# A change to a kernel

A Trainium2 kernel in Tile. Each change is traced through the code before it is run; then its result is given, and at the end why.

## The inputs

From the reference program:

~~~python
D_MODEL = 1024
BATCH = 1
SEQ = 1024
DEPTH = 1
DEC_BATCH = 1
DEC_SEQ = 64
PAST_LEN = 512
CHUNK = 64
N_HEADS_A = 16
N_KV_A = 4
HEAD_DIM_A = 64
GROUP_A = N_HEADS_A // N_KV_A
WINDOW = 128
WINDOW_CHUNKS = WINDOW // CHUNK
BAND = (WINDOW_CHUNKS + 1) * CHUNK
ROT_DIM = HEAD_DIM_A // 4
ROPE_THETA = 500000.0
WIDTH_A = N_HEADS_A * HEAD_DIM_A
KV_WIDTH_A = N_KV_A * HEAD_DIM_A
N_HEADS_B = 8
HEAD_DK_B = 128
HEAD_DV_B = 128
CONV_W = 4
QK_WIDTH_B = N_HEADS_B * HEAD_DK_B
WIDTH_B = N_HEADS_B * HEAD_DV_B
CONV_CH = 2 * QK_WIDTH_B + WIDTH_B
SPLITS = (WIDTH_A, KV_WIDTH_A, KV_WIDTH_A, WIDTH_A, CONV_CH, N_HEADS_B, N_HEADS_B, WIDTH_B, D_MODEL, D_MODEL)
D_IN = sum(SPLITS)
ALPHA = (2.0 * DEPTH) ** 0.25
BETA_INIT = (8.0 * DEPTH) ** -0.25
LN_EPS = 1e-5
RMS_EPS = 1e-6
L2_EPS = 1e-6
NEG_INF = -1e30
kernel_name = "hybrid_swa_sink_gated_deltanet_stream_step"
_first_inputs = setup_inputs
_narrow_inputs = setup_inputs
~~~

The reference program's inputs, by name, type and shape:

~~~text
x_prompt: float32 [1, 1024, 1024]
x_sample: float32 [1, 64, 1024]
cache_attn_k: float32 [1, 128, 4, 64]
cache_attn_v: float32 [1, 128, 4, 64]
state_conv: float32 [1, 3, 3072]
state_delta: float32 [1, 8, 128, 128]
w_in: float32 [1024, 8720]
attn_sinks: float32 [16]
conv_w: float32 [4, 3072]
a_log: float32 [8]
dt_bias: float32 [8]
delta_norm_w: float32 [128]
w_o_attn: float32 [1024, 1024]
w_o_delta: float32 [1024, 1024]
w_out: float32 [1024, 1024]
ln_g: float32 [1024]
ln_b: float32 [1024]
~~~

## The kernel

This version passes the check below. Parts that the changes do not touch are left out, as marked.

~~~python
# ... lines 1 to 3 stand in the diff
import concourse.bass as bass
import concourse.tile as tile
from concourse import mybir
from concourse.bass_utils import run_bass_kernel_spmd
F32 = mybir.dt.float32
F32R = mybir.dt.float32r
I32 = mybir.dt.int32
U8 = mybir.dt.uint8
AF = mybir.ActivationFunctionType
ALU = mybir.AluOpType
AX = mybir.AxisListType
PSUM = bass.MemoryType.PSUM
DRAM = bass.MemoryType.DRAM
D = 1024
SEQ = 1024
DEC = 64
NT = SEQ + DEC
KT = 8
PAST = 512
CH = 64
NCH = SEQ // CH + 1
NPAIR = 4
# ... lines 26 to 29 left out
GROUPS = ((0, 384), (384, 384), (768, 320))
PBW = 6 * NT
KW = SEQ + 128 + DEC
# ... lines 33 to 38 stand in the diff
        self.nc, self.tc, self.I, self.O = nc, tc, I, O
        self.n = 0
        self.hp = 0
        self.wn = 0
    def nm(self, s):
        self.n += 1
        return f"{s}_{self.n}"
    @contextmanager
    def urgent(self):
        tc = self.tc
        p = tc.cur_priority
        tc.cur_priority = self.hp
        yield
        self.hp = tc.cur_priority
        tc.cur_priority = p
    def t(self, pool, shape, tag, dt=F32, bufs=None):
        kw = {} if bufs is None else {"bufs": bufs}
        return pool.tile(shape, dt, tag=tag, name=self.nm(tag), **kw)
    def ps(self, shape=(128, 512)):
        return self.bgp.tile([128, 512], F32, tag="bg", name=self.nm("bg"), bufs=5)
    def pjt(self):
        return self.pjp.tile([128, 512], F32, tag="pj", name=self.nm("pj"), bufs=3)
# ... lines 61 to 63 left out
    def rsqrt(self, out, a, tag, w):
# ... lines 65 to 70 left out
        nc.vector.tensor_scalar(out.bitcast(I32), ti, -1.0, float(0x5F3759DF), ALU.mult, ALU.add)
        for _ in range(3):
            nc.vector.tensor_tensor(tf, out, out, ALU.mult)
# ... lines 74 to 80 stand in the diff
            raw = self.t(self.wp, [128, KT, 128], "wraw", bufs=2)
            hi = self.t(self.wp, [128, KT, 128], "whi", F32R, bufs=2)
            lo = self.t(self.wp, [128, KT, 128], "wlo", F32R, bufs=2)
            for i in range(parts):
                k = slice(i * KT // parts, (i + 1) * KT // parts)
                nc.sync.dma_start(raw[:, k], self.I["w_tiles"][self.wn][:, k])
                self.split(hi[:, k], lo[:, k], raw[:, k])
            self.wn += 1
        return hi, lo
# ... lines 90 to 97 stand in the diff
        if edge:
            for g, (a, n) in enumerate(GROUPS):
# ... lines 100 to 106 stand in the diff
        else:
# ... lines 108 to 114 stand in the diff
        raw = self.t(self.pl, [128, KT, NT], "pl")
        self.ring = [self.t(self.rp, [128, 2, NT], "ring", F32R) for _ in range(KT)]
        self.w0 = []
        for g, (a, n) in enumerate(GROUPS):
            if g < 2:
                self.w0.append(self.weights(4 if g == 0 else 2))
            step = 1 if g == 0 else 2
            with self.urgent():
                for i, k in enumerate(range(0, KT, step)):
                    q = nc.scalar if i % 2 == 0 else nc.sync
                    q.dma_start(raw[:, k : k + step, a : a + n], self.I["xT"][k : k + step, :, a : a + n].rearrange("k p n -> p k n"))
                for kt in range(KT):
                    xk = self.ring[kt]
                    self.split(xk[:, 0, a : a + n], xk[:, 1, a : a + n], raw[:, kt, a : a + n])
# ... lines 129 to 134 stand in the diff
            with self.urgent():
                xk = self.t(self.rp, [128, 2, NT], "ring", F32R)
                self.split(xk[:, 0, :], xk[:, 1, :], raw[kt])
            new.append(xk)
        self.ring = new
    def consts(self):
        nc, I = self.nc, self.I
        cf = self.t(self.cp, [128, 2 * 128 + 2 * 64], "cf")
        nc.scalar.dma_start(cf, I["cf"])
        c = lambda i: cf[:, i * 128 : (i + 1) * 128]
        self.ident, self.stru2 = c(0), c(1)
        c = lambda i: cf[:, 256 + i * 64 : 256 + (i + 1) * 64]
        self.cmask, self.id64 = (c(i) for i in range(2))
# ... lines 148 to 160 left out
        self.ncv = self.t(self.cp, [128, 24, 2, 3], "ncv")
    def vab(self):
        nc, I = self.nc, self.I
        wt = self.t(self.pl, [128, 2, KT, 272], "pl", F32R)
        hi, lo = wt[:, 0], wt[:, 1]
        for k in (0, 4):
            wr = self.t(self.wp, [128, 4, 272], "wraw", bufs=2)
            nc.sync.dma_start(wr, I["w_vab"][k : k + 4].rearrange("k p c -> p k c"))
            self.split(hi[:, k : k + 4], lo[:, k : k + 4], wr)
        cg = []
        for i in range(2):
# ... lines 172 to 178 stand in the diff
        for t in range(9):
            m = 128 if t < 8 else 64
            ps = self.pjt()
            o = ps[:m, :272]
            for kt in range(KT):
                xh, xl = (self.ring[kt][:, s, t * 128 : t * 128 + m] for s in (0, 1))
                self.mm(o, xh, hi[:, kt], kt == 0, False)
                self.mm(o, xl, hi[:, kt], False, False)
# ... lines 187 to 192 stand in the diff
        gb = self.t(self.tiny, [128, 18, 8], "gb")
        g4 = gb.rearrange("p (t two) c -> p t two c", two=2)
        nc.vector.tensor_copy(g4[0:64, :, 0, :], abt[0:64, :, 0:8])
        nc.vector.tensor_copy(g4[64:128, :, 0, :], sw[64:128, :, 8:16])
        nc.vector.tensor_copy(g4[0:64, :, 1, :], sw[0:64, :, 0:8])
        nc.vector.tensor_copy(g4[64:128, :, 1, :], abt[64:128, :, 8:16])
        gbr = gb.rearrange("p c k -> p k c")
        W = [128, 4, NCH]
# ... lines 201 to 204 left out
        nc.scalar.activation(ex, aa, AF.Exp, scale=-1.0)
# ... lines 206 to 208 left out
        nc.scalar.activation(ea, self.alog, AF.Exp)
        nc.vector.tensor_scalar(ea, ea, -1.0, None, ALU.mult)
        nc.vector.tensor_tensor(g, g, ea[:, :, None].to_broadcast(W), ALU.mult)
        self.g = g
        be = self.t(self.cp, W, "beta")
        nc.scalar.activation(be, gbr[:, 4:8, :NCH], AF.Exp, scale=-1.0)
        nc.vector.tensor_scalar(be, be, 1.0, None, ALU.add)
# ... lines 216 to 221 stand in the diff
            self.mm(ps[:, i * cols : (i + 1) * cols], m, gf)
        dec = self.t(self.cp, [128, 4, 4, NCH], "dec")
        nc.scalar.activation(dec.rearrange("p a b c -> p (a b c)"), ps[:, : 4 * cols], AF.Exp)
        self.egc, self.kd, egl0, egl1 = (dec[:, i] for i in range(4))
        self.egl = (egl0, egl1)
        self.negc = self.t(self.cp, W, "negc")
        nc.vector.tensor_scalar(self.negc, self.egc, -1.0, None, ALU.mult)
    def rope(self, ps, a, n, dst):
        nc = self.nc
        raw, sh = (self.t(self.rq, [128, 384], s, bufs=2) for s in ("rraw", "rsh"))
# ... lines 232 to 240 left out
    def branch_a_keys(self):
        nc, I = self.nc, self.I
# ... lines 243 to 245 left out
        nc.scalar.dma_start(self.cv, I["cache_v"])
        self.rqp = rq = self.tc.tile_pool(name="rq", bufs=1)
        self.rq = rq.__enter__()
        cs = self.t(self.rq, [128, 2, NT], "cs")
        nc.scalar.dma_start(cs, I["rope"])
        self.cosT, self.sinT = cs[:, 0], cs[:, 1]
        for g, (a, n) in enumerate(GROUPS):
# ... lines 253 to 272 stand in the diff
            def ev(g, a, n, ps):
# ... lines 274 to 280 stand in the diff
        nc.sync.dma_start(self.O["o_nvs"][0:64], self.cv[64:128, :])
        nc.sync.dma_start(self.O["o_nvs"][64:128], self.V[0:64, 8, :])
    def gate_project(self, dst):
        nc = self.nc
        for t in range(8):
            def ev(g, a, n, ps):
# ... lines 287 to 294 stand in the diff
        if cp == 8:
            spans = [(0, SEQ, 0, SEQ, 192)]
        elif cp == 0:
            spans = [(0, 0, 128, 0, 64), (1, 64, 64, 0, 128)]
        else:
            c = 2 * cp
            spans = [(0, c * 64, 0, (c - 2) * 64, 192), (1, c * 64 + 64, 0, (c - 1) * 64, 192)]
        nb = len(spans)
# ... lines 303 to 318 left out
        ns = self.nsink[:, g, :, None].to_broadcast([128, 2, nb])
        nc.vector.scalar_tensor_tensor(nm[:, :, :nb], mx[:, :, :nb], -0.125, ns, ALU.mult, ALU.min)
        nc.vector.tensor_tensor(es[:, :, :nb], nm[:, :, :nb], ns, ALU.subtract)
        nc.scalar.activation(es[:, :, :nb], es[:, :, :nb], AF.Exp)
        P = self.t(self.at, [128, 2, 384], "P", bufs=2)
        for u in range(2):
            for b, qc, off, k0, nk in spans:
                lo, w = b * 192 + off, nk
# ... lines 327 to 352 stand in the diff
        if cp == 8:
            terms = [[(self.cv[:, vs], r(0, full)), (self.V[lw, 8, vs], r(1, lw))]]
        elif cp == 0:
            terms = [[(self.V[lw, 0, vs], r(1, lw))], [(self.V[:, 0, vs], r(2, full))]]
        else:
            terms = [
                [(self.V[:, cp - 1, vs], r(0, full)), (self.V[lw, cp, vs], r(1, lw))],
                [(self.V[:, cp, vs], r(2, full)), (self.V[up, cp - 1, vs], r(1, up))],
# ... lines 361 to 385 stand in the diff
                prev = [None]
                def ev(g, a, n, ps, s=s, h=h, ct=ct, prev=prev):
                    pre = self.t(self.bp, [128, 390], "pre", bufs=2)
                    if g == 0:
                        nc.gpsimd.memset(pre[:, 0:3], 0.0)
                    else:
                        nc.gpsimd.tensor_copy(pre[:, 0:3], prev[0][:, 384:387])
                    if g < 2:
                        nc.scalar.activation(pre[:, 3 : 3 + n], ps, AF.Copy)
                        w = n
                    else:
                        nc.scalar.activation(pre[:, 3:259], ps[:, :256], AF.Copy)
                        nc.gpsimd.tensor_copy(pre[:, 259:262], self.sconv[:, ct, :])
                        nc.scalar.activation(pre[:, 262:326], ps[:, 256:320], AF.Copy)
                        w = 323
                        nc.gpsimd.tensor_copy(self.ncv[:, ct, 0, :], pre[:, 256:259])
                        nc.gpsimd.tensor_copy(self.ncv[:, ct, 1, :], pre[:, 323:326])
                    acc = self.t(self.bp, [128, 384], "acc", bufs=2)
                    th = self.t(self.mp, [128, 384], "gt", bufs=3)
                    cw = lambda j: self.convw[:, ct, j : j + 1]
                    nc.scalar.activation(acc[:, :w], pre[:, 0:w], AF.Copy, scale=cw(0))
                    for j in range(1, 4):
                        nc.vector.scalar_tensor_tensor(acc[:, :w], pre[:, j : j + w], cw(j), acc[:, :w], ALU.mult, ALU.add)
                    nc.scalar.activation(th[:, :w], acc[:, :w], AF.Tanh, scale=0.5)
                    for i, m in ((0, n),) if g < 2 else ((0, 256), (259, 64)):
                        c = (a + (i and 256)) // CH
                        o = qkv[:, s, c : c + m // CH, h, :]
# ... lines 413 to 420 stand in the diff
            def ev(g, a, n, ps):
                th = self.t(self.mp, [128, 384], "gt", bufs=3)
# ... lines 423 to 449 stand in the diff
        nc.vector.tensor_tensor(d["MT"][:, cs], pv[:, :, 1, :], dt[:, :n], ALU.mult)
    def blocks(self, p, d):
        nc = self.nc
        MT = d["MT"]
        W = [128, NCH]
        rk, F, nF, nk = (self.t(self.bp, W, s, bufs=2) for s in ("rk", "F", "nF", "nk"))
        ss = d["ss"]
        nc.vector.tensor_scalar(ss, ss, 4 * L2_EPS, None, ALU.add)
# ... lines 458 to 483 left out
        for i in range(1, 16):
            t = tmp[:, :, :i, :i]
            nc.vector.tensor_tensor(t, T[:, :, :i, :i].rearrange("p b j c -> p b c j"),
                                    mu[:, i, :, None, :i].to_broadcast([128, 2, i, i]), ALU.mult)
            nc.vector.tensor_reduce(T[:, :, i, :i], t, AX.X, ALU.add)
        for nm, pat in (("XC", "p b i j -> p j b i"), ("UC", "p b i j -> p i b j")):
            a, o = w2(), self.t(self.bp, [128, 512], nm, bufs=1)
# ... lines 491 to 497 stand in the diff
        q2, k2, v2 = (qkv[:, s] for s in range(3))
        MT = d["MT"]
        X, V, Y = (self.t(self.bp, [128, 4, 32], s, bufs=2) for s in ("X", "V", "Y"))
        U = self.t(self.bp, [128, 4, 64], "U", bufs=2)
        Q = [slice(32 * k, 32 * k + 32) for k in range(4)]
        def spread(dst, src, m, w):
            S = [128, n, 2, w]
            nc.gpsimd.tensor_tensor(dst[:, :n].rearrange("p c (b j) -> p c b j", j=w), src[:, :, None, :].to_broadcast(S),
                                    m[:, None, :, None].to_broadcast(S), ALU.mult)
        def mul(l, r, quads=(0, 1, 2, 3), shift=0):
            ps = self.ps()
            for i in range(n):
# ... lines 510 to 550 stand in the diff
            ks = self.ps()
            for h in range(2):
                self.mm(ks[HS[h], 0:128], k2[:, c, h], S[:, h, :])
            for h in range(2):
                self.mm(ks[HS[h], 128:256], q2[:, c, h], S[:, h, :])
            R = self.t(self.bp, [128, 128], "R", bufs=2)
# ... lines 557 to 562 stand in the diff
        for h in range(2):
# ... lines 564 to 569 stand in the diff
            self.mm(kv[:, 0:128], e["kd"][HS[h], i, :], vn[HS[h], :])
            if S is None:
                nc.vector.tensor_copy(Sn[:, h], kv[:, 0:128])
            else:
                nc.vector.scalar_tensor_tensor(Sn[:, h], S[:, h], self.egl[h][:, p, c : c + 1], kv[:, 0:128], ALU.mult, ALU.add)
        pv = self.ps()
        for h in range(2):
            self.mm(pv[HS[h], 0:128], d["P"][HS[h], c, :], vn[HS[h], :])
        o = q2[:, c].rearrange("p h t -> p (h t)")
        pvv = pv[:, 0:128]
        if S is None:
            nc.vector.tensor_copy(o, pvv)
        else:
# ... lines 583 to 608 stand in the diff
        self.rsqrt(rq, ssq, "r17", NCH)
        nc.vector.tensor_scalar(rq, rq, 128.0 ** -0.5, None, ALU.mult)
        nc.vector.tensor_tensor(sso, sso, rq, ALU.mult)
        nc.vector.scalar_tensor_tensor(sso, sso, 1.0 / 128, rq, ALU.mult, ALU.mult)
        nc.vector.tensor_scalar(sso, sso, RMS_EPS, None, ALU.add)
# ... lines 614 to 634 stand in the diff
            def ev(g, a, n, ps):
                tg = self.t(self.mp, [128, 384], "gt", bufs=3)
# ... lines 637 to 643 stand in the diff
        self.wo = self.t(self.pl, [128, KT, D], "pl", F32R), self.t(self.fp, [128, KT, D], "wolo", F32R)
        for t in range(8):
            def ev(g, a, n, ps):
                tg = self.t(self.mp, [128, 384], "gt", bufs=3)
                ha = self.t(self.fp, [128, 384], "ha", bufs=2)
                nc.sync.dma_start(ha[:, :n], self.hA[t, :, a : a + n])
                nc.sync.dma_start(tg[:, :n], self.gB[t, :, a : a + n])
                nc.vector.scalar_tensor_tensor(tg[:, :n], tg[:, :n], 1.0, ps, ALU.add, ALU.mult)
                nc.vector.tensor_tensor(self.h[:, t, a : a + n], ha[:, :n], tg[:, :n], ALU.add)
            if t:
                for kt in (t - 1,) if t < 7 else (6, 7):
                    with self.urgent():
# ... lines 656 to 662 stand in the diff
        new = []
        for kt in range(KT):
            with self.urgent():
                xk = self.t(self.rp, [128, 2, NT], "ring", F32R)
                for a, n in ((0, NT),) if kt < KT - 1 else GROUPS:
                    self.split(xk[:, 0, a : a + n], xk[:, 1, a : a + n], self.h[:, kt, a : a + n])
            new.append(xk)
        lng = self.t(self.pl, [128, 2, D], "pl")
        nc.sync.dma_start(lng, I["ln"])
        for t in range(9):
# ... lines 673 to 679 left out
            pss = [self.ps() if first else self.pjt() for _ in range(2)]
            order = [(kt, hf) for kt in range(KT) for hf in range(2)] if first else [(kt, hf) for hf in range(2) for kt in range(KT)]
            for kt, hf in order:
                cs = slice(hf * 512, hf * 512 + 512)
# ... lines 684 to 688 left out
                if kt == KT - 1:
                    nc.vector.scalar_tensor_tensor(r[:m, cs], ps[:m], 0.25 / ALPHA, x[:m, cs], ALU.mult, ALU.add)
                    nc.vector.bn_stats(st[:m, hf], r[:m, cs])
            nc.vector.bn_aggr(mv[:m], st[:m].rearrange("p a b -> p (a b)"))
            va, rs = (self.t(self.tiny, [128, 1], s, bufs=2) for s in ("va", "rs"))
            nc.vector.tensor_scalar(va[:m], mv[:m, 1:2], LN_EPS / ALPHA ** 2, None, ALU.add)
            self.rsqrt(rs[:m], va[:m], "rl", 1)
# ... lines 696 to 701 stand in the diff
            pool = lambda name, **kw: es.enter_context(tc.tile_pool(name=name, bufs=1, **kw))
            self.cp = pool("cp")
            self.tiny = pool("tiny")
            self.rp = es.enter_context(tc.tile_pool(name="rp", bufs=8))
            self.wp = pool("wp")
# ... lines 707 to 709 left out
            self.prodA, self.prodB, self.gA, self.gB, self.zsd, self.hA = (
                dp.tile([8, 128, NT], F32, tag=s, name=s) for s in ("prodA", "prodB", "gA_d", "gB_d", "zs_d", "hA_d"))
            self.hp = tc.cur_priority
            tc.cur_priority = self.hp + 1_000_000
            with tc.tile_pool(name="mp", bufs=1) as self.mp:
                with tc.tile_pool(name="pla", bufs=2) as self.pl:
                    self.load_x()
# ... lines 717 to 758 stand in the diff
    "o_nkp": (128, 2, 128),
    "o_nks": (128, 2, 128),
    "o_nvp": (128, 256),
    "o_nvs": (128, 256),
    "o_nc": (128, 24, 2, 3),
    "o_nd": (2, 8, 128, 128),
# ... lines 765 to 767 left out
    for gp in range(2):
# ... lines 769 to 771 left out
def tables():
# ... lines 773 to 785 left out
    same = (i[:, None] // 64) == (i[None, :] // 64)
    f = lambda a: np.asarray(a, np.float32)
    ident = np.eye(128, dtype=np.float32)
    swap = f(i[:, None] == (i[None, :] + 64) % 128)
    tri2 = f(same & (i[:, None] <= i[None, :]))
    stru2 = f(same & (i[:, None] > i[None, :]))
    onelo = f(np.broadcast_to(i[:, None] < 64, (128, 128)))
    onehi = f(np.broadcast_to(i[:, None] >= 64, (128, 128)))
    p, j = (i % 64)[:, None], np.arange(64)[None, :]
    cmask, id64 = f(j >= p), f(p == j)
    cf = np.concatenate([ident, stru2, cmask, id64], axis=1)
    cg = np.concatenate([swap, tri2, onelo, onehi], axis=1)
# ... lines 798 to 801 left out
def kernel(x_prompt, x_sample, cache_attn_k, cache_attn_v, state_conv, state_delta, w_in, attn_sinks, conv_w,
# ... lines 803 to 817 left out
    tiles = [lay(w[:, np.concatenate(cols)], len(cols))]
    tiles.append(lay(a(w_o_attn)[np.concatenate(qc)], 8))
    tiles.append(lay(a(w_o_delta), 8))
    ev, od = np.arange(0, 8, 2), np.arange(1, 8, 2)
    vab = np.concatenate([1280 + np.arange(256), 5632 + ev, 5640 + ev, 5632 + od, 5640 + od])
    rope, cf, cg, masks = tables()
# ... lines 824 to 848 left out
    I = {k: nc.dram_tensor(k, v.shape, mybir.dt.from_np(v.dtype), kind="ExternalInput").ap() for k, v in ins.items()}
    O = {k: nc.dram_tensor(k, s, F32, kind="ExternalOutput").ap() for k, s in OUTS.items()}
# ... lines 851 to 854 left out
    nk = lambda v: c(v.reshape(2, 64, 2, 128).transpose(3, 2, 0, 1)).reshape(1, 128, 4, 64)
# ... lines 856 to 859 left out
~~~

## The check

Each version is built for the chip and then run in the instruction-level simulator with its race detector on. The run must end, and the outputs must be finite and agree with the reference within bounds. A version can fail by a data race, a semaphore race, a deadlock, NaN or inf, wrong values, a read of memory that it has not written, or a refusal by the build. The simulator fills memory that was never written with NaN and refuses most reads of bytes that still belong to an earlier tile. Tile gives a tile its slot at its first write; tiles of one tag take their slots in the order in which the code first writes them, while other ready work may be reordered; a deadlock over slots is found when the kernel is built. The race detector takes semaphore waits and drains, with what follows from them, as order. Queue order serves between TensorE's matmuls and transposes, except in the row-tile case below; on another engine it does not order a compute instruction's write after an earlier compute instruction's read, whatever the distance. It also counts as data races, when nothing orders them, two engines on one PSUM bank and 32-partition quadrant, reads included; two matmuls from different row tiles of one tiling mode into one bank and quadrant; and two Pool instructions in which different Q7 cores both read or both write the same 16 partitions, the cores being counted from each operand's start partition. A wait on an engine's compute instruction covers its earlier compute instructions. Most reads of SBUF or PSUM bytes last written under another tensor's name are refused, padding included.

## Change 1, to the kernel above

~~~diff
--- before.py
+++ after.py
@@ -1,3 +1,4 @@
+import itertools
 from contextlib import ExitStack, contextmanager
 import numpy as np
 import concourse.bacc as bacc
@@ -33,6 +34,11 @@
 NTILE_W = 2 + 8 + 8 + 8 + 8 + 32 + 16
 SWAPMASK = [i + 8 if i < 8 else i - 8 if i < 16 else i for i in range(32)]
 HS = (slice(0, 64), slice(64, 128))
+SHORT = 2200
+BLOCKS = 60000
+NORM = 8000
+STEP = (1800, 1600, 2200)
+PROD = 4000
 CGROUPS = ((0, 4), (4, 4), (8, 4), (12, 4), (16, 1))
 class Build:
     def __init__(self, nc, tc, I, O):
@@ -74,7 +80,31 @@
             nc.vector.scalar_tensor_tensor(tf, tf, -0.5, a, ALU.mult, ALU.mult)
             nc.vector.scalar_tensor_tensor(out, tf, 1.5, out, ALU.add, ALU.mult)
     def mm(self, o, l, r, start=True, stop=True):
-        self.nc.tensor.matmul(o, l, r, start=start, stop=stop)
+        self.tc.keep_in_program_order(self.nc.tensor.matmul(o, l, r, start=start, stop=stop))
+    def tr(self, o, x):
+        self.tc.keep_in_program_order(self.nc.tensor.transpose(o, x, self.ident))
+    def weave(self, chain, fill, scale=1.0):
+        tc = self.tc
+        need = 0
+        base = tc.cur_priority
+        lead, rest = base, base + 400_000
+        for want in chain:
+            lead = tc.cur_priority
+            tc.cur_priority = rest
+            need += want * scale
+            while need > 0:
+                n = next(fill, None)
+                if n is None:
+                    need = 0
+                else:
+                    need -= n
+            rest = tc.cur_priority
+            tc.cur_priority = lead
+        tc.cur_priority = rest
+    @staticmethod
+    def drain(work):
+        for _ in work:
+            pass
     def weights(self, parts=1):
         nc = self.nc
         with self.urgent():
@@ -90,8 +120,11 @@
     def mm3(self, ps, hi, lo, kt, a, n, first, last):
         xk = self.ring[kt]
         self.mm(ps, hi[:, kt, :], xk[:, 0, a : a + n], first, False)
+        yield n
         self.mm(ps, hi[:, kt, :], xk[:, 1, a : a + n], False, False)
+        yield n
         self.mm(ps, lo[:, kt, :], xk[:, 0, a : a + n], False, last)
+        yield n
     def project(self, evac, edge=False, w=None):
         hi, lo = w or self.weights()
         pss = [None] * 3
@@ -100,7 +133,7 @@
                 pss[g] = self.pjt()
             for kt in range(KT):
                 for g, (a, n) in enumerate(GROUPS):
-                    self.mm3(pss[g][:, :n], hi, lo, kt, a, n, kt == 0, kt == KT - 1)
+                    yield from self.mm3(pss[g][:, :n], hi, lo, kt, a, n, kt == 0, kt == KT - 1)
             with self.urgent():
                 for g, (a, n) in enumerate(GROUPS):
                     evac(g, a, n, pss[g][:, :n])
@@ -108,7 +141,7 @@
             for g, (a, n) in enumerate(GROUPS):
                 ps = self.pjt()
                 for kt in range(KT):
-                    self.mm3(ps[:, :n], hi, lo, kt, a, n, kt == 0, kt == KT - 1)
+                    yield from self.mm3(ps[:, :n], hi, lo, kt, a, n, kt == 0, kt == KT - 1)
                 evac(g, a, n, ps[:, :n])
     def load_x(self):
         nc = self.nc
@@ -129,6 +162,16 @@
     def fetch(self, src, raw, order=range(KT)):
         for kt in order:
             self.nc.sync.dma_start(raw[kt], src[kt])
+    def refill(self, raw, src):
+        self.fetch(src, raw, range(len(raw)))
+        w = self.weights()
+        raw = list(raw)
+        while len(raw) < KT:
+            raw.append(self.t(self.wp, [128, NT], "wraw", bufs=2))
+            with self.urgent():
+                self.fetch(src, raw, (len(raw) - 1,))
+        self.reload(raw)
+        return w
     def reload(self, raw):
         new = []
         for kt in range(KT):
@@ -172,7 +215,6 @@
             c = self.t(self.mp, [128, 256], "gt", bufs=3)
             nc.scalar.dma_start(c, I["cg"][:, i * 256 : (i + 1) * 256])
             cg += [c[:, :128], c[:, 128:]]
-        swap, tri2, onelo, onehi = cg
         self.V = self.t(self.ap, [128, 9, 256], "V")
         abt = self.t(self.tiny, [128, 9, 16], "abt")
         nc.vector.memset(abt, 0.0)
@@ -187,6 +229,10 @@
                 self.mm(o, xh, lo[:, kt], False, kt == KT - 1)
             nc.scalar.activation(self.V[:m, t, :], ps[:m, :256], AF.Copy)
             nc.scalar.activation(abt[:m, t, :], ps[:m, 256:272], AF.Copy)
+        return abt, cg
+    def gates(self, abt, cg):
+        nc = self.nc
+        swap, tri2, onelo, onehi = cg
         sw = self.ps()
         self.mm(sw[:, :144], swap, abt.rearrange("p t c -> p (t c)"))
         sw = sw[:, :144].rearrange("p (t c) -> p t c", c=16)
@@ -216,6 +262,7 @@
         nc.vector.reciprocal(be, be)
         self.beta = be
         gf = g.rearrange("p a c -> p (a c)")
+        yield 18 * 384
         ps = self.ps()
         cols = 4 * NCH
         for i, m in enumerate((tri2, self.stru2, onelo, onehi)):
@@ -253,20 +300,23 @@
             for gp in range(2):
                 ps = self.ps()[:, :n]
                 for kt in range(KT):
-                    self.mm3(ps, *self.w0[gp], kt, a, n, kt == 0, kt == KT - 1)
+                    self.drain(self.mm3(ps, *self.w0[gp], kt, a, n, kt == 0, kt == KT - 1))
                 if g < 2:
                     dst = [(self.kT[:, gp, a : a + n], 0, n)]
                 else:
                     w = SEQ - a
                     dst = [(self.kT[:, gp, a:SEQ], 0, w), (self.kT[:, gp, SEQ + 128 : KW], w, n - w)]
                 self.rope(ps, a, n, dst)
-    def branch_a_project(self):
+    def branch_a_project(self, gates):
         nc = self.nc
         self.q = self.t(self.pl, [128, 4, NCH, 2, CH], "pl")
         for t in range(8):
             def ev(g, a, n, ps):
                 self.rope(ps, a, n, [(self.q[:, t // 2, a // CH : (a + n) // CH, t % 2, :], 0, n)])
-            self.project(ev)
+            work = self.project(ev)
+            if t == 0:
+                self.weave(gates, work)
+            self.drain(work)
         self.rqp.__exit__(None, None, None)
         self.sz = self.t(self.pl, [128, KT, NT], "pl")
         for t in range(8):
@@ -274,7 +324,7 @@
                 th = self.t(self.mp, [128, 384], "gt", bufs=3)
                 nc.scalar.activation(th[:, :n], ps, AF.Tanh, scale=0.5)
                 nc.vector.scalar_tensor_tensor(self.sz[:, t, a : a + n], th[:, :n], 1.0, ps, ALU.add, ALU.mult)
-            self.project(ev)
+            self.drain(self.project(ev))
         nc.sync.dma_start(self.O["o_nkp"], self.kT[:, :, SEQ - 128 : SEQ])
         nc.sync.dma_start(self.O["o_nks"], self.kT[:, :, KW - 128 : KW])
         nc.sync.dma_start(self.O["o_nvp"], self.V[:, 7, :])
@@ -287,8 +337,8 @@
                 th = self.t(self.mp, [128, 384], "gt", bufs=3)
                 nc.scalar.activation(th[:, :n], ps, AF.Tanh, scale=0.5)
                 nc.sync.dma_start(dst[t, :, a : a + n], th[:, :n])
-            self.project(ev)
-    def attend(self, cp, gp, hf, o):
+            yield from self.project(ev)
+    def scores(self, cp, gp, hf):
         nc = self.nc
         g = 2 * gp + hf
         h0 = 64 * hf
@@ -327,26 +377,33 @@
                 nc.scalar.activation(P[:, u, lo : lo + w], sc[u][:, lo : lo + w], AF.Exp, bias=nm[:, u, b : b + 1], scale=0.125, accum_out=sm[:, u, b : b + 1])
         nc.vector.tensor_tensor(sm[:, :, :nb], sm[:, :, :nb], es[:, :, :nb], ALU.add)
         nc.vector.reciprocal(sm[:, :, :nb], sm[:, :, :nb])
-        PT = self.t(self.at, [128, 3, 2, 128], "PT", bufs=2)
         for u in range(2):
             for b, qc, off, k0, nk in spans:
                 lo, w = b * 192 + off, nk
                 nc.vector.tensor_scalar(P[:, u, lo : lo + w], P[:, u, lo : lo + w], sm[:, u, b : b + 1], None, ALU.mult)
+        return P
+    def flip(self, cp, P):
+        nc = self.nc
+        PT = self.t(self.at, [128, 3, 2, 128], "PT", bufs=2)
+        if cp == 0:
+            parts = [(1, 128, 64), (2, 256, 128)]
+        elif cp == 8:
+            parts = [(0, 0, 128), (1, 128, 64)]
+        else:
+            parts = [(0, 0, 128), (1, 128, 128), (2, 256, 128)]
+        for u in range(2):
             ps = self.ps()
-            if cp == 0:
-                parts = [(1, 128, 64), (2, 256, 128)]
-            elif cp == 8:
-                parts = [(0, 0, 128), (1, 128, 64)]
-            else:
-                parts = [(0, 0, 128), (1, 128, 128), (2, 256, 128)]
             for j, c0, w in parts:
-                nc.tensor.transpose(ps[:w, j * 128 : (j + 1) * 128], P[:, u, c0 : c0 + w], self.ident)
+                self.tr(ps[:w, j * 128 : (j + 1) * 128], P[:, u, c0 : c0 + w])
             ev = nc.vector.tensor_copy if u else nc.scalar.copy
-            if nb == 2 and cp > 0:
+            if 0 < cp < 8:
                 ev(PT[:, :, u, :], ps[:, :384].rearrange("p (j m) -> p j m", m=128))
             else:
                 for j, c0, w in parts:
                     ev(PT[:w, j, u, :], ps[:w, j * 128 : (j + 1) * 128])
+        return PT
+    def values(self, cp, gp, hf, PT, o):
+        g = 2 * gp + hf
         vs = slice(g * 64, g * 64 + 64)
         r = lambda j, p: PT[p, j].rearrange("p u m -> p (u m)")
         full, lw, up = slice(0, 128), slice(0, 64), slice(64, 128)
@@ -361,25 +418,33 @@
             ]
         for b, tl in enumerate(terms):
             for i, (l, rr) in enumerate(tl):
-                self.mm(o[b][h0 : h0 + 64, :256], l, rr, i == 0, i == len(tl) - 1)
+                self.mm(o[HS[hf], 256 * b : 256 * b + 256], l, rr, i == 0, i == len(tl) - 1)
     def attention(self):
         nc = self.nc
-        for cp in range(9):
-            for gp in range(2):
-                nb = 1 if cp == 8 else 2
-                o = [self.ps() for _ in range(nb)]
-                for hf in range(2):
-                    self.attend(cp, gp, hf, o)
-                for b in range(nb):
-                    c0 = (2 * cp + b) * 64
-                    s = self.sz[:, 4 * gp : 4 * gp + 4, c0 : c0 + 64]
-                    nc.vector.tensor_tensor(s, o[b][:, :256].rearrange("p (t q) -> p t q", q=64), s, ALU.mult)
-        for t in range(8):
-            nc.sync.dma_start(self.prodA[t], self.sz[:, t, :])
-    def pair_project(self, p):
-        nc = self.nc
-        pb = self.t(self.plb, [128, PBW], "plb")
-        qkv = pb.rearrange("p (s c h t) -> p s c h t", s=3, h=2, t=CH)
+        units = [(cp, gp, hf) for cp in range(9) for gp in range(2) for hf in range(2)]
+        P, PT, o = {}, {}, None
+        for i in range(len(units) + 2):
+            if i > 1:
+                cp, gp, hf = unit = units[i - 2]
+                if hf == 0:
+                    o = self.ps()
+                self.values(cp, gp, hf, PT.pop(unit), o)
+                if hf == 1:
+                    n = 1 if cp == 8 else 2
+                    s = self.sz[:, 4 * gp : 4 * gp + 4, 128 * cp : 128 * cp + 64 * n].rearrange("p t (b q) -> p t b q", q=64)
+                    for b in range(n):
+                        nc.vector.tensor_tensor(s[:, :, b], o[:, 256 * b : 256 * b + 256].rearrange("p (t q) -> p t q", q=64), s[:, :, b], ALU.mult)
+                    if gp == 1 and cp in (3, 7, 8):
+                        lo, hi = {3: (0, 512), 7: (512, 1024), 8: (1024, NT)}[cp]
+                        nc.sync.dma_start(self.prodA[:, :, lo:hi].rearrange("t p n -> p t n"), self.sz[:, :, lo:hi])
+            if 0 < i <= len(units):
+                unit = units[i - 1]
+                PT[unit] = self.flip(unit[0], P.pop(unit))
+            if i < len(units):
+                P[units[i]] = self.scores(*units[i])
+            yield 10100
+    def pair_project(self, p, qkv):
+        nc = self.nc
         for s in range(3):
             for h in range(2):
                 ct = 8 * s + 2 * p + h
@@ -413,8 +478,8 @@
                         v = lambda x: x[:, i : i + m].rearrange("p (c t) -> p c t", t=CH)
                         nc.vector.scalar_tensor_tensor(o, v(th), 1.0, v(acc), ALU.add, ALU.mult)
                     prev[0] = pre
-                self.project(ev)
-        return qkv
+                yield from self.project(ev)
+                self.ready[p] += 1
     def zb_project(self, p):
         nc = self.nc
         for h in range(2):
@@ -423,27 +488,31 @@
                 nc.scalar.activation(th[:, :n], ps, AF.Tanh, scale=0.5)
                 nc.vector.scalar_tensor_tensor(th[:, :n], th[:, :n], 1.0, ps, ALU.add, ALU.mult)
                 nc.sync.dma_start(self.zsd[2 * p + h, :, a : a + n], th[:, :n])
-            self.project(ev, edge=(p == NPAIR - 1 and h == 1))
-    def products(self, p, grp, qkv, d):
+            yield from self.project(ev, edge=(p == NPAIR - 1 and h == 1))
+    def decay(self, p, grp):
+        nc = self.nc
+        c0, n = grp
+        S = [128, n, 64]
+        gm = self.t(self.bp, [128, 4, 64], "w1k", bufs=3)
+        nc.gpsimd.tensor_tensor(gm[:, :n], self.cmask[:, None, :].to_broadcast(S), self.g[:, p, c0 : c0 + n, None].to_broadcast(S), ALU.mult)
+        ps = self.ps()
+        self.mm(ps[:, : n * 64], self.stru2, gm[:, :n].rearrange("p c i -> p (c i)"))
+        dt = self.t(self.bp, [128, 4, 64], "w1k", bufs=3)
+        nc.scalar.activation(dt[:, :n].rearrange("p c i -> p (c i)"), ps[:, : n * 64], AF.Exp)
+        nc.gpsimd.tensor_tensor(dt[:, :n], dt[:, :n], self.cmask[:, None, :].to_broadcast(S), ALU.mult)
+        return dt
+    def products(self, grp, qkv, d, dt):
         nc = self.nc
         c0, n = grp
         cs = slice(c0, c0 + n)
         S = [128, n, 64]
-        k2 = qkv[:, 1]
-        gm = self.t(self.bp, [128, 4, 64], "w1k", bufs=2)
-        nc.vector.tensor_tensor(gm[:, :n], self.cmask[:, None, :].to_broadcast(S), self.g[:, p, cs, None].to_broadcast(S), ALU.mult)
-        ps = self.ps()
-        self.mm(ps[:, : n * 64], self.stru2, gm[:, :n].rearrange("p c i -> p (c i)"))
-        dt = self.t(self.bp, [128, 4, 64], "w1k", bufs=2)
-        nc.scalar.activation(dt[:, :n].rearrange("p c i -> p (c i)"), ps[:, : n * 64], AF.Exp)
-        nc.gpsimd.tensor_tensor(dt[:, :n], dt[:, :n], self.cmask[:, None, :].to_broadcast(S), ALU.mult)
         ps = self.ps()
         for i in range(n):
             c = c0 + i
             for h in range(2):
-                self.mm(ps[HS[h], i * 128 : i * 128 + 128], k2[:, c, h], qkv[:, 0:2, c, h])
+                self.mm(ps[HS[h], i * 128 : i * 128 + 128], qkv[:, 1, c, h], qkv[:, 0:2, c, h])
         pv = ps[:, : n * 128].rearrange("p (c s i) -> p c s i", s=2, i=64)
-        dg = self.t(self.bp, [128, 4, 64], "w1k", bufs=2)
+        dg = self.t(self.bp, [128, 4, 64], "w1k", bufs=3)
         nc.vector.tensor_tensor(dg[:, :n], pv[:, :, 1, :], self.id64[:, None, :].to_broadcast(S), ALU.mult)
         nc.vector.tensor_reduce(d["ss"][:, cs], dg[:, :n], AX.X, ALU.add)
         nc.vector.tensor_tensor(d["P"][:, cs], pv[:, :, 0, :], dt[:, :n], ALU.mult)
@@ -491,7 +560,7 @@
             nc.scalar.activation(a.rearrange("p (x b y) -> p x b y", b=2, y=16), T.rearrange(pat), AF.Copy)
             nc.vector.transpose(o, a)
             d[nm] = o.rearrange("p (j c) -> p c j", c=32)
-    def prep(self, p, grp, qkv, d):
+    def prep(self, p, grp, qkv, d, e):
         nc = self.nc
         c0, n = grp
         cs = slice(c0, c0 + n)
@@ -510,41 +579,45 @@
                 for q in quads:
                     self.mm(ps[Q[q + shift], i * 32 : i * 32 + 32], l(q, i), r[Q[q], i, :])
             return ps[:, : n * 32].rearrange("p (c i) -> p c i", i=32)
+        def turn(t):
+            ps = self.ps()
+            for i in range(n):
+                self.tr(ps[:, i * 128 : (i + 1) * 128], t[:, c0 + i].rearrange("p h t -> p (h t)"))
+            return ps[:, : n * 128].rearrange("p (c d) -> p c d", d=128)
+        B = [128, n, 128]
         spread(X, d["XC"][:, cs], self.m16, 16)
         spread(V, d["UC"][:, cs], self.m16, 16)
+        ps = turn(k2)
+        e["kd"] = self.t(self.bp, [128, 4, 128], "t2k", bufs=4)
+        nc.vector.tensor_tensor(e["kd"][:, :n], ps, self.kd[:, p, cs, None].to_broadcast(B), ALU.mult)
+        yield SHORT
         y = mul(lambda q, i: MT[Q[q], c0 + i, 32 * (q % 2) : 32 * (q % 2) + 32], X)
         nc.scalar.activation(Y[:, :n], y, AF.Copy)
+        yield SHORT
         zu = mul(lambda q, i: Y[Q[q], i, :], V)
         z = mul(lambda q, i: V[Q[q], i, :], Y)
         nc.vector.copy_predicated(X[:, :n], self.masks[:, 0, None, :].to_broadcast([128, n, 32]), z)
         nc.vector.copy_predicated(V[:, :n], self.masks[:, 1, None, :].to_broadcast([128, n, 32]), zu)
+        ps = turn(v2)
+        e["vs"] = self.t(self.bp, [128, 4, 128], "t2k", bufs=4)
+        nc.vector.tensor_tensor(e["vs"][:, :n], ps, d["nk"][:, cs, None].to_broadcast(B), ALU.mult)
+        yield SHORT
         y = mul(lambda q, i: MT[Q[q], c0 + i, 32:64], X, (0, 2), 1)
         spread(U, V[:, :n], self.m32, 32)
         Y = self.t(self.bp, [128, 4, 32], "Y", bufs=2)
         for q in (1, 3):
             nc.scalar.activation(Y[Q[q], :n], y[Q[q]], AF.Copy)
+        yield SHORT
         zu = mul(lambda q, i: Y[Q[q], i, :], V, (1, 3), -1)
         for q in (0, 2):
             nc.vector.tensor_copy(U[Q[q], :n, 32:64], zu[Q[q]])
-        e = {"U": U}
-        def tr(t):
-            ps = self.ps()
-            for i in range(n):
-                nc.tensor.transpose(ps[:, i * 128 : (i + 1) * 128], t[:, c0 + i].rearrange("p h t -> p (h t)"), self.ident)
-            return ps[:, : n * 128].rearrange("p (c d) -> p c d", d=128)
-        B = [128, n, 128]
-        ps = tr(k2)
-        e["kd"] = self.t(self.bp, [128, 4, 128], "t2k", bufs=4)
-        nc.vector.tensor_tensor(e["kd"][:, :n], ps, self.kd[:, p, cs, None].to_broadcast(B), ALU.mult)
-        ps = tr(v2)
-        e["vs"] = self.t(self.bp, [128, 4, 128], "t2k", bufs=4)
-        nc.vector.tensor_tensor(e["vs"][:, :n], ps, d["nk"][:, cs, None].to_broadcast(B), ALU.mult)
-        ps = tr(q2)
+        e["U"] = U
+        ps = turn(q2)
         junk = self.t(self.bp, [128, 128], "junk", bufs=1)
         for i in range(n):
             nc.scalar.activation(junk, ps[:, i], AF.Square, accum_out=d["ssq"][:, c0 + i : c0 + i + 1])
-        return e
-    def step(self, p, c, i, e, qkv, S, d):
+        yield SHORT
+    def step(self, p, c, i, e, qkv, S, d, out):
         nc = self.nc
         q2, k2 = qkv[:, 0], qkv[:, 1]
         if S is not None:
@@ -557,6 +630,7 @@
             nc.vector.scalar_tensor_tensor(R, ks[:, 0:128], self.negc[:, p, c : c + 1], e["vs"][:, i], ALU.mult, ALU.add)
             qs = self.t(self.bp, [128, 128], "qs", bufs=2)
             nc.scalar.activation(qs, ks[:, 128:256], AF.Copy, scale=self.egc[:, p, c : c + 1])
+            yield STEP[0]
         else:
             R = e["vs"][:, i]
         vt = self.ps()
@@ -564,6 +638,7 @@
             self.mm(vt[HS[h], 0:128], e["U"][HS[h], i, :], R[HS[h], :])
         vn = self.t(self.bp, [128, 128], "vn", bufs=2)
         nc.scalar.activation(vn, vt[:, 0:128], AF.Copy, scale=d["F"][:, c : c + 1])
+        yield STEP[1]
         Sn = self.t(self.bp, [128, 2, 128], "S", bufs=3)
         for h in range(2):
             kv = self.ps()
@@ -583,26 +658,44 @@
             nc.vector.tensor_tensor(o, qs, pvv, ALU.add)
         junk = self.t(self.bp, [128, 128], "junk", bufs=1)
         nc.scalar.activation(junk, o, AF.Square, accum_out=d["sso"][:, c : c + 1])
-        return Sn
-    def delta(self, p, qkv):
-        nc = self.nc
-        d = {s: self.t(self.bp, [128, NCH], s, bufs=2) for s in ("ss", "ssq", "sso")}
-        s0 = self.t(self.bp, [128, 2, 128], "S0")
-        nc.sync.dma_start(s0, self.I["state_delta"][2 * p : 2 * p + 2].rearrange("h d e -> d h e"))
+        out.append(Sn)
+        yield STEP[2]
+    def ahead(self, p, qkv, d):
+        nc = self.nc
+        for s in ("ss", "ssq", "sso"):
+            d[s] = self.t(self.bp, [128, NCH], s, bufs=2)
+        d["S0"] = self.t(self.bp, [128, 2, 128], "S0")
+        nc.sync.dma_start(d["S0"], self.I["state_delta"][2 * p : 2 * p + 2].rearrange("h d e -> d h e"))
         for s in ("P", "MT"):
             d[s] = self.t(self.bp, [128, NCH, 64], s, bufs=1)
-        for grp in CGROUPS:
-            self.products(p, grp, qkv, d)
+        dt = self.decay(p, CGROUPS[0])
+        yield PROD
+        for gi, grp in enumerate(CGROUPS):
+            nxt = self.decay(p, CGROUPS[gi + 1]) if gi < 4 else None
+            self.products(grp, qkv, d, dt)
+            dt = nxt
+            yield PROD
         self.blocks(p, d)
-        S = None
-        for gi, grp in enumerate(CGROUPS):
-            e = self.prep(p, grp, qkv, d)
-            if gi == 4:
-                S = s0
-            for i in range(grp[1]):
-                S = self.step(p, grp[0] + i, i, e, qkv, S, d)
+        yield BLOCKS
+    def steps(self, p, qkv, d):
+        nc = self.nc
+        e = {}
+        yield from self.prep(p, CGROUPS[0], qkv, d, e)
+        out = [None]
+        for gi, (c0, n) in enumerate(CGROUPS):
+            nxt = {}
+            side = self.prep(p, CGROUPS[gi + 1], qkv, d, nxt) if gi < 4 else iter(())
+            for i in range(n):
+                S = d["S0"] if gi == 4 else out[-1]
+                for want in self.step(p, c0 + i, i, e, qkv, S, d, out):
+                    next(side, None)
+                    yield want
+            self.drain(side)
+            e = nxt
             if gi >= 3:
-                nc.scalar.dma_start(self.O["o_nd"][gi - 3, 2 * p : 2 * p + 2].rearrange("h d e -> d h e"), S)
+                nc.scalar.dma_start(self.O["o_nd"][gi - 3, 2 * p : 2 * p + 2].rearrange("h d e -> d h e"), out[-1])
+    def norm(self, p, qkv, d):
+        nc = self.nc
         ssq, sso = d["ssq"], d["sso"]
         rq, ro = (self.t(self.bp, [128, NCH], s, bufs=2) for s in ("rq", "ro"))
         nc.vector.tensor_scalar(ssq, ssq, 4 * L2_EPS, None, ALU.add)
@@ -614,21 +707,36 @@
         self.rsqrt(ro, sso, "r17", NCH)
         nc.vector.tensor_tensor(ro, ro, rq, ALU.mult)
         q2 = qkv[:, 0]
+        yield NORM
         for c0, n in CGROUPS:
             on, zs = (self.t(self.bp, [128, 4, 128], "t2k", bufs=4) for _ in range(2))
             zv = zs.rearrange("p c d -> p (c d)")[:, : n * 128].rearrange("p (h m) -> p h m", h=2)
             hc = (slice(2 * p, 2 * p + 2), slice(None), slice(c0 * 64, (c0 + n) * 64))
             nc.scalar.dma_start(zv, self.zsd[hc].rearrange("h p m -> p h m"))
-            ps = self.ps()
             for i in range(n):
                 c = c0 + i
                 nc.vector.tensor_scalar(on[:, i], q2[:, c].rearrange("p h t -> p (h t)"), ro[:, c : c + 1], None, ALU.mult)
-                nc.tensor.transpose(ps[:, i * 128 : (i + 1) * 128], on[:, i], self.ident)
+            yield SHORT
+            ps = self.ps()
+            for i in range(n):
+                self.tr(ps[:, i * 128 : (i + 1) * 128], on[:, i])
             for h in range(2):
                 o = zv[:, h].rearrange("p (c t) -> p c t", t=64)
                 nc.vector.scalar_tensor_tensor(o, ps[:, : n * 128].rearrange("p (c h t) -> p h c t", h=2, t=64)[:, h],
                                                self.dnw, o, ALU.mult, ALU.mult)
             nc.scalar.dma_start(self.prodB[hc].rearrange("h p m -> p h m"), zv)
+            yield SHORT
+    @staticmethod
+    def both(a, b):
+        a, b = iter(a), iter(b)
+        live = [a, b]
+        while live:
+            for g in list(live):
+                w = next(g, None)
+                if w is None:
+                    live.remove(g)
+                else:
+                    yield w
     def out_a(self, w):
         nc = self.nc
         for t in range(8):
@@ -637,7 +745,7 @@
                 nc.sync.dma_start(tg[:, :n], self.gA[t, :, a : a + n])
                 nc.vector.scalar_tensor_tensor(tg[:, :n], tg[:, :n], 1.0, ps, ALU.add, ALU.mult)
                 nc.sync.dma_start(self.hA[t, :, a : a + n], tg[:, :n])
-            self.project(ev, edge=t in (0, 7), w=None if t else w)
+            yield from self.project(ev, edge=t in (0, 7), w=None if t else w)
     def out_b(self, w):
         nc = self.nc
         self.h = self.t(self.pl, [128, KT, NT], "pl")
@@ -656,7 +764,7 @@
                         raw = self.t(self.wp, [128, D], "wraw", bufs=2)
                         nc.sync.dma_start(raw, self.I["w_out"][kt])
                         self.split(self.wo[0][:, kt], self.wo[1][:, kt], raw)
-            self.project(ev, edge=t in (0, 7), w=None if t else w)
+            yield from self.project(ev, edge=t in (0, 7), w=None if t else w)
     def final(self):
         nc, I = self.nc, self.I
         whi, wlo = self.wo
@@ -696,6 +804,21 @@
             nc.vector.scalar_tensor_tensor(r[:m], r[:m], mv[:m, 0:1], lng[:m, 0], ALU.subtract, ALU.mult)
             nc.vector.scalar_tensor_tensor(r[:m], r[:m], rs[:m], lng[:m, 1], ALU.mult, ALU.add)
             nc.sync.dma_start(self.O["o_y"][t * 128 : t * 128 + m], r[:m])
+    def fills(self, qkv):
+        self.ready = [0] * NPAIR
+        for p in range(NPAIR + 1):
+            if p < NPAIR:
+                pb = self.t(self.plb, [128, PBW], "plb")
+                qkv[p] = pb.rearrange("p (s c h t) -> p s c h t", s=3, h=2, t=CH)
+            if p > 0:
+                yield from self.zb_project(p - 1)
+            if p < NPAIR:
+                yield from self.pair_project(p, qkv[p])
+        self.nc.sync.dma_start(self.O["o_nc"], self.ncv)
+        pa = self.t(self.plb, [128, PBW // NT, NT], "plb")
+        self.pa = [pa[:, k] for k in range(PBW // NT)]
+        w = self.refill(self.pa, self.prodA)
+        yield from self.out_a(w)
     def run(self):
         tc = self.tc
         with ExitStack() as es:
@@ -717,42 +840,31 @@
                     self.consts()
                     with tc.tile_pool(name="ap", bufs=1) as self.ap:
                         self.branch_a_keys()
-                        self.vab()
-                        self.branch_a_project()
+                        self.branch_a_project(self.gates(*self.vab()))
+                        gates = itertools.chain(self.gate_project(self.gA), self.gate_project(self.gB))
                         with tc.tile_pool(name="at", bufs=1) as self.at:
-                            self.attention()
-                        self.gate_project(self.gA)
-                        self.gate_project(self.gB)
+                            self.weave(self.attention(), gates)
+                        self.drain(gates)
                 with tc.tile_pool(name="plb", bufs=2) as self.plb:
                     with tc.tile_pool(name="bp", bufs=1) as self.bp:
+                        qkv, D = {}, [{} for _ in range(NPAIR)]
+                        fill = self.fills(qkv)
+                        next(fill)
+                        before = iter(())
                         for p in range(NPAIR):
-                            base = tc.cur_priority
-                            qkv = self.pair_project(p)
-                            if p == NPAIR - 1:
-                                pa = self.t(self.plb, [128, PBW // NT, NT], "plb")
-                                pa = [pa[:, k] for k in range(PBW // NT)]
-                                self.fetch(self.prodA, pa, range(len(pa)))
-                            tc.cur_priority = base + 500_000
-                            self.zb_project(p)
-                            tc.cur_priority = base + 200_000
-                            self.delta(p, qkv)
-                            tc.cur_priority = base + 1_000_000
-                        self.nc.sync.dma_start(self.O["o_nc"], self.ncv)
-                        w = self.weights()
-                        while len(pa) < KT:
-                            pa.append(self.t(self.wp, [128, NT], "wraw", bufs=2))
-                            with self.urgent():
-                                self.fetch(self.prodA, pa, (len(pa) - 1,))
-                        self.reload(pa)
-                        self.out_a(w)
+                            while self.ready[p] < 4:
+                                next(fill)
+                            self.weave(self.both(before, self.ahead(p, qkv[p], D[p])), fill)
+                            while self.ready[p] < 6:
+                                next(fill)
+                            self.weave(self.steps(p, qkv[p], D[p]), fill)
+                            before = self.norm(p, qkv[p], D[p])
+                        self.weave(before, fill)
+                        self.drain(fill)
+                        w = self.refill(self.pa, self.prodB)
                 with tc.tile_pool(name="plc", bufs=2) as self.pl:
-                    w = self.weights()
-                    pb = self.t(self.pl, [128, KT, NT], "pl")
-                    pb = [pb[:, k] for k in range(KT)]
-                    self.fetch(self.prodB, pb)
-                    self.reload(pb)
                     with tc.tile_pool(name="fp", bufs=1) as self.fp:
-                        self.out_b(w)
+                        self.drain(self.out_b(w))
                         self.final()
 OUTS = {
     "o_y": (NT, D),
~~~

### Trace

1. Hunks in order.
- `import itertools`; weave weights `SHORT` to `PROD`.
- `mm` and the new `tr` go through `keep_in_program_order`; `weave` and `drain` are added.
- `mm3` and `project` become generators (tag `pj`, 3 slots).
- `refill`: six views of `pa` (tag `plb`), two `wraw` tiles, `ring`.
- `vab` is split into `vab` and `gates`; `cg` lives in tag `gt` (3 slots).
- `branch_a_project` weaves `gates` with projection t=0.
- `attend` becomes `scores`, `flip`, `values`; `o` becomes one `bg` bank; `prodA` is stored in three DMAs.
- `decay` is split from `products`; `w1k` goes from 2 to 3 slots; `gm` moves to GpSimd.
- `prep`: `turn(k2)` and `turn(v2)` move earlier (`t2k`, 4 slots).
- `delta` becomes `ahead`, `steps`, `norm`.
- `fills` and `run`: projections are interleaved with the delta rule; `plb` has 2 slots; `prodB` is loaded into `pa`.

2. Do the `cg` tiles starve tag `gt`? Both stay live until the last matmuls of `gates`. During `yield 18 * 384` the fill emits 18 matmuls of q projection t=0, group 0. Its `ev` calls `rope`, whose printed lines use `rq` tags. `gates` ends before the first `gt` request in the `sz` loop, so the third slot is not even needed.

3. Attention pipeline. Trip i emits `values(i-2)`, `flip(i-1)`, `scores(i)`. `PT(i-1)` takes the slot of `PT(i-3)`, read by `values` on trip i-1. `P(i)` takes the slot of `P(i-2)`, read by `flip` on trip i-1. Both readers come earlier in TensorE order. Lines 303 to 318, which allocate `sc`, are left out. From an hf=0 trip to the end of the next hf=1 `values`, the `bg` requests are `o`, two for `flip` and, going by `sc[u]`, two scores: five of five. The next request is in the hf=1 `flip`, after the `values` matmuls that let `o` be evacuated.

4. Does the shared bank `o` lose a partial sum? Each group is emitted whole: b=0 in columns 0:256 (start, then stop), then b=1 in 256:512. The Trainium skill, "PSUM — Partial Sum Buffer", says a first matmul clears bits and not data, over the bank and the written quadrants. The group b=0 is complete before b=1 starts, so nothing adds to it afterwards. hf=1 writes partitions 64:128, other quadrants.

5. Do two row tiles of one mode now meet in `o`? For 0<cp<8 the four matmuls into `o[HS[hf]]` are:
- b=0: `V[:, cp-1]` with K=128, then `V[lw, cp]` with `r(1, lw)`, K=64, rows 0:64, M=64.
- b=1: `V[:, cp]` with K=128, then `V[up, cp-1]` with `r(1, up)`, K=64, rows 64:128, M=64.

Before the change `o[0]` and `o[1]` were two `self.ps()` tiles, so the `lw` matmul and the `up` matmul wrote different banks. Now `o[HS[hf], 256 * b : 256 * b + 256]` puts both in one 512-column bank, on the same partitions 64·hf to 64·hf+64. Both are 64×64 tiles, at row positions 0 and 64. The same skill page says different row tiles must not access one bank at once and that software has to synchronise them.

6. What orders the two? They are two instructions apart in the TensorE queue, with the K=128 matmul between them. Queue order does not count across row tiles of one tiling mode in one bank and quadrant. `keep_in_program_order` by its name fixes issue order, and no printed line adds a completion wait. The K=128 matmul and the `up` matmul wait only for `PT` and `V`. `PT` was written by the copies of trip i-1, which precede the `lw` matmul and so carry no order from it. The fill yields only at the end of the trip, after all four matmuls. The columns are disjoint, and Tile gives two TensorE instructions on one bank queue order only. First occurrence: unit (1,0,0), index 4, on trip i=6. For cp=0, b=0 has `lw` only and b=1 is K=128; cp=8 has one group. This is an unordered bank conflict on every schedule from cp=1 to 7.

7. `prodA` stores. At `gp == 1`, cp=3 the columns 0:512 of all eight `sz` planes are finished (cp 0 to 3, 128 columns each). cp=7 closes 512:1024 and cp=8 closes 1024:1088. The shapes are [128, 8, n] on both sides.

8. Can a build deadlock pre-empt the race, through tag `plb`? Fill weight per projection is 3·8·1088 = 26112. `ahead` asks 6·4000+60000 = 84000. `steps` asks 5·2200 + 16·5600 + 3800 = 104400, since chunk 0 skips `STEP[0]`. `norm` asks 8000+10·2200 = 30000.
- p=0: 4 projections, then 84000 (3.2 projections) reaches position 7.2; 6 to 8 is `zb(0)`. `steps(0)` reaches 11.2, inside `pair(1)` (8 to 14).
- p=1: `ready[1]` reaches 4 at position 12. The weave asks 114000 (4.4 projections) and ends at 16.4.
- The first write of `qkv[2]` is the first evacuation after position 16, and it needs the slot of `qkv[0]`.
- `both` alternates seven `ahead` yields with `norm`. `BLOCKS` comes in round 7, at a running total of 8000+24000+5·2200+60000 = 103000, plus 2200, which is position about 16.03. Rounds 8 to 11 add 8800 and end at 16.37.
- The first evacuation follows 24 matmuls of 384 = 9216, position 16.35. The last reads of `q2` in `norm(0)` precede round 10's yield (total 111800, position 16.28), so they come first.

9. Later pairs. `steps(1)` ends at 20.4, and `pair(2)` spans 16 to 22. With `ready[2]` at 4 already, the weave reaches 24.7 and `qkv[3]` is first written at 24.35. Offsets from 20.37: round 7 ends at 24.3, and round 10's `on` writes come after about 24.5. The ScalarE and VectorE evacuation into `qkv[3]` is thus traced before the last VectorE reads of `qkv[1]`. Those reads need `t2k` slots freed by transposes emitted at 24.4 and later. TensorE has three `pj` slots: groups 0, 1 and 2 fill 24.0 to 25.0 without a release, so those transposes can run. The blocked write can be overtaken by other ready work, and no cycle is certain.

10. `pa` takes the slot of `qkv[2]` at position 32, after `zb(3)`. `steps(2)` ends at 28.7, the next weave at 33.1. Only DMAs wait on that slot, but the `out_a` matmuls from 32.0 depend on them through `ring`. `BLOCKS` starts at offset (8000+24000+11000)/26112 = 1.65, position 30.4, and runs to 32.7. So `out_a` matmuls are placed in TensorE order before `norm(2)` rounds 8 to 11. They need `pa`, which needs the release of `qkv[2]`, whose last reads are `on` for groups 3 and 4. After round 7 `norm` has completed groups 0 to 2 (yields: NORM, then two each). Group 3 `on` and `zs` take two `t2k` slots and group 4 the other two; all four were freed by groups 1 and 2. The `on` writes need no TensorE work, so `qkv[2]` is released. The cycle does not close.

11. `w1k`, 3 slots: order gm0, dt0, gm1, dt1, dg0, gm2. dt1 reuses gm0, dg0 needs dt0's slot if taken in rotation, but gm1 is free after its matmul and slots come from a free pool. `t2k` in `steps` holds kd and vs for two groups: four of four, with the readers of group g-1 emitted earlier. The GpSimd `gm` operands are all SBUF from partition 0.

12. Weighing. The slot orders of steps 8 to 11 are tight but close on the printed lines; a build deadlock remains possible, not shown. The conflict of steps 5 and 6, `V[lw, cp]` against `V[up, cp - 1]` in one bank and quadrant, has no wait between the matmuls in the printed code. The forecast is a data race reported in `values` at cp=1.

Verdict before the run: it fails with a data race (chance of passing: 22 in 100).

### Result

The version failed with a data race.

~~~text
PsumBankConflict: PSUM bank conflict (core 0): PE WRITE(bg_321_2682) and the earlier PE WRITE(bg_321_2682) both use PSUM bank 4, partitions 0-31, and nothing orders them: the earlier instruction is PE instruction #1739 and engine PE is only synchronized with PE instructions through #1706. PSUM collision: two Tensor Engine matmuls from different row tiles (stationary operands at SBUF partitions 0 and 64, tiling mode 64x64) write the same PSUM bank quadrant (partitions 0-63 and 0-63) without ordering. The PE array runs different row tiles of one tiling mode concurrently; on trn2 this is NRT error 1004 (PSUM_COLLISION) at 4 or more fp32 columns per matmul and silently wrong sums at 1-2 columns.
Prior Instruction I-2684 :  PE Matmult out=[dt.float32@bg_321_2682_set:[[512, 64], [1, 256]]] in=[dt.float32@PT_306_2608_set+256:[[768, 64], [1, 256]], dt.float32@V_48_414_set+256:[[2304, 64], [1, 64]]] start_tensor_calc=False stop_tensor_calc=True tile_size=(64, 64) tile_position=(0, 0) 
Current Instruction I-2686 :  PE Matmult out=[dt.float32@bg_321_2682_set+256:[[512, 64], [1, 256]]] in=[dt.float32@PT_306_2608_set+49408:[[768, 64], [1, 256]], dt.float32@V_48_414_set+147456:[[2304, 64], [1, 64]]] start_tensor_calc=False stop_tensor_calc=True tile_size=(64, 64) tile_position=(64, 0) 
~~~

## Trying a fix

Steps 5 and 6 found this fault. I-2684 is the `V[lw, cp]` matmul (row position 0) and I-2686 the `V[up, cp - 1]` one (row position 64), both into `bg_321_2682`. Each `b` needs its own bank again; the `scores`, `flip`, `values` pipeline can stay.

~~~diff
--- before.py
+++ after.py
@@ -419,5 +419,5 @@
         for b, tl in enumerate(terms):
             for i, (l, rr) in enumerate(tl):
-                self.mm(o[HS[hf], 256 * b : 256 * b + 256], l, rr, i == 0, i == len(tl) - 1)
+                self.mm(o[b][HS[hf], :256], l, rr, i == 0, i == len(tl) - 1)
     def attention(self):
         nc = self.nc
@@ -428,5 +428,5 @@
                 cp, gp, hf = unit = units[i - 2]
                 if hf == 0:
-                    o = self.ps()
+                    o = [self.ps() for _ in range(1 if cp == 8 else 2)]
                 self.values(cp, gp, hf, PT.pop(unit), o)
                 if hf == 1:
@@ -434,5 +434,5 @@
                     s = self.sz[:, 4 * gp : 4 * gp + 4, 128 * cp : 128 * cp + 64 * n].rearrange("p t (b q) -> p t b q", q=64)
                     for b in range(n):
-                        nc.vector.tensor_tensor(s[:, :, b], o[:, 256 * b : 256 * b + 256].rearrange("p (t q) -> p t q", q=64), s[:, :, b], ALU.mult)
+                        nc.vector.tensor_tensor(s[:, :, b], o[b][:, :256].rearrange("p (t q) -> p t q", q=64), s[:, :, b], ALU.mult)
                     if gp == 1 and cp in (3, 7, 8):
                         lo, hi = {3: (0, 512), 7: (512, 1024), 8: (1024, NT)}[cp]
~~~

With one bank per `b`, the `lw` and `up` matmuls of one unit never share one, and `hf` still separates quadrants. Two `o` tiles leave three of the five `bg` slots for two `flip` tiles and, likely, two score tiles. The last request waits for an evacuation of `flip`, which needs no later TensorE work, so no deadlock is expected. The failing version had passed its build, which eases the `plb` worry; a hidden race in the woven delta rule remains possible. Chance of passing: 72 in 100.

The patched version passed the check.

The run confirms that one bank per `b` removes the reported conflict and that the two `o` tiles fit the five `bg` slots; the patched version was not run on a chip. The patch cures the fault: no two matmuls of one `values` call from different row tiles of one tiling mode now share a bank and quadrant. It gives up the shared bank for `o`, one part of the change, and with it a `bg` slot. The two score tiles in the forecast are a guess at left-out lines, marked as likely.

## Why change 1 failed

The rule, stated by the message and by the Trainium skill, "PSUM — Partial Sum Buffer": different row tiles of one tiling mode must not write one bank and quadrant without synchronization. The check does not count queue order between them. The passing kernel had the same `terms`, but each [128, 512] fp32 tile, `o[0]` and `o[1]`, filled a bank of its own.

Message and page agree on error 1004 from 4 columns up, and these matmuls write 256. Whether the K=128 matmul between the two keeps them apart on a chip was not run.

The trace in hindsight. Steps 5 and 6 decided it and named the reported pair.

False, without effect on the outcome:
- Step 9, "round 7 ends at 24.3": 20.37 + 105200/26112 = 24.4.
- Step 9, "slots freed by transposes emitted at 24.4 and later": the four slots come from groups 1 and 2, whose transposes are emitted by about 22.0.
- Step 10, "(8000+24000+11000)/26112 = 1.65": six `SHORT` yields precede `BLOCKS`, so 45200/26112 = 1.73, position 30.5. Its "runs to 32.7" is likewise 28.73 + 105200/26112 = 32.8.

Step 3 guessed two score banks from left-out lines; step 2 rested on the partly printed `rope`. The failing version was built and reached the simulator, which settles the slot deadlock doubts of steps 8 to 11. The patched version passed, so the check found no second fault behind the first.

To carry over. When two PSUM tiles are merged into column ranges of one bank, list the operand start partition and tile size of every matmul that writes it. Two of one tiling mode from different row tiles onto the same quadrant need separate banks, or a completion wait or an explicit drain between them.
